# Host-packed weight and input layouts, a transposed first input, and reordered start-up and up-projection matmuls in the two-layer trunk kernel

A Trainium2 kernel in Tile, reviewed for correctness before it was run.

## The reference

~~~python
import jax
import jax.numpy as jnp
from jax import lax
import numpy as np
D_MODEL = 1024
BATCH = 1
SEQ = 256
DEPTH = 2
RWKV_HEADS = 8
RWKV_HEAD_DIM = 64
RWKV_W = RWKV_HEADS * RWKV_HEAD_DIM
DECAY_LORA = 64
ICLR_LORA = 64
GATE_LORA = 128
VRES_LORA = 32
GN_EPS = 64e-5
GMLP_GROUPS = 4
GMLP_W = 512
GMLP_GROUP_DIM = GMLP_W // GMLP_GROUPS
CHUNK = 128
LRU_HEADS = 8
LRU_W = 512
LRU_HEAD_DIM = LRU_W // LRU_HEADS
CONV_WIDTH = 4
LRU_C = 8.0
N_BRANCH = 3
BRANCH_W = 512
D_FF = 2816
LN_EPS = 1e-5
ALPHA = (2 * DEPTH) ** 0.25
BETA = (8 * DEPTH) ** -0.25
OFF_R = 0
OFF_K = OFF_R + RWKV_W
OFF_V = OFF_K + RWKV_W
OFF_W = OFF_V + RWKV_W
OFF_A = OFF_W + DECAY_LORA
OFF_G = OFF_A + ICLR_LORA
RWKV_COLS = OFF_G + GATE_LORA
OFF_GU = RWKV_COLS
OFF_GV = OFF_GU + GMLP_W
OFF_LX = OFF_GV + GMLP_W
OFF_LY = OFF_LX + LRU_W
OFF_GATE = OFF_LY + LRU_W
N_IN = OFF_GATE + N_BRANCH * D_MODEL
kernel_name = 'hybrid_rwkv7_gmlp_rglru_deepnorm'
def layer_norm(x, g, b, eps=LN_EPS):
    xf = x.astype(jnp.float32)
    mu = jnp.mean(xf, -1, keepdims=True)
    var = jnp.mean(jnp.square(xf - mu), -1, keepdims=True)
    y = (xf - mu) * lax.rsqrt(var + eps) * g.astype(jnp.float32) + b.astype(jnp.float32)
    return y.astype(x.dtype)
def swiglu(x, w1, w3, w2):
    return (jax.nn.silu(x @ w1) * (x @ w3)) @ w2
def token_shift(z):
    return jnp.pad(z, ((0, 0), (1, 0), (0, 0)))[:, :-1]
def rwkv7_wkv(r, w, k, v, kk, a):
    B, _, H, N = r.shape
    xs = tuple(jnp.swapaxes(t, 0, 1) for t in (r, w, k, v, kk, a))
    def step(state, inp):
        r_t, w_t, k_t, v_t, kk_t, a_t = inp
        sa = jnp.einsum('bhvk,bhk->bhv', state, -kk_t)
        state = (state * w_t[:, :, None, :]
                 + sa[..., None] * (kk_t * a_t)[:, :, None, :]
                 + v_t[..., None] * k_t[:, :, None, :])
        return state, jnp.einsum('bhvk,bhk->bhv', state, r_t)
    state0 = jnp.zeros((B, H, N, N), jnp.float32)
    _, out = lax.scan(step, state0, xs)
    return jnp.swapaxes(out, 0, 1)
def rwkv7_branch(z, v_first, w0, w2, a0, a2, g2, k_k, k_a, r_k, gn_g, gn_b, vres):
    B, S, _ = z.shape
    f32 = jnp.float32
    heads = lambda t: t.reshape(B, S, RWKV_HEADS, RWKV_HEAD_DIM).astype(f32)
    r = z[..., OFF_R:OFF_K]
    k = z[..., OFF_K:OFF_V]
    v = z[..., OFF_V:OFF_W]
    zw = z[..., OFF_W:OFF_A]
    za = z[..., OFF_A:OFF_G]
    zg = z[..., OFF_G:RWKV_COLS]
    v_raw = v
    if vres is not None:
        v0, v1, v2 = vres
        v = v + (v_first - v) * jax.nn.sigmoid(v0 + (v @ v1) @ v2)
    w_log = -jax.nn.softplus(-(w0 + jnp.tanh(zw) @ w2)) - 0.5
    decay = jnp.exp(-jnp.exp(w_log.astype(f32)))
    a = jax.nn.sigmoid(a0 + za @ a2)
    g = jax.nn.sigmoid(zg) @ g2
    kk = heads(k * k_k)
    kk = kk / jnp.maximum(jnp.linalg.norm(kk, axis=-1, keepdims=True), 1e-12)
    k = k * (1.0 + (a - 1.0) * k_a)
    rh, kh, vh = heads(r), heads(k), heads(v)
    o = rwkv7_wkv(rh, heads(decay), kh, vh, kk, heads(a))
    mu = jnp.mean(o, -1, keepdims=True)
    var = jnp.mean(jnp.square(o - mu), -1, keepdims=True)
    o = ((o - mu) * lax.rsqrt(var + GN_EPS)).reshape(B, S, RWKV_W) * gn_g + gn_b
    bonus = jnp.sum(rh * kh * r_k, -1, keepdims=True) * vh
    o = (o + bonus.reshape(B, S, RWKV_W)) * g
    return o.astype(z.dtype), v_raw
def gmlp_branch(zu, zv, ln_g, ln_b, ws, sb):
    B, S, _ = zu.shape
    u = jax.nn.gelu(zu)
    v = layer_norm(jax.nn.gelu(zv), ln_g, ln_b)
    vc = v.reshape(B, S // CHUNK, CHUNK, GMLP_GROUPS, GMLP_GROUP_DIM)
    mask = jnp.tril(jnp.ones((CHUNK, CHUNK), dtype=bool))
    wm = jnp.where(mask[None], ws, jnp.zeros_like(ws))
    s = jnp.einsum('gts,bcsgd->bctgd', wm, vc) + jnp.swapaxes(sb, 0, 1)[None, None, :, :, None]
    return u * s.reshape(B, S, GMLP_W)
def rglru_branch(zx, zy, conv_w, conv_b, wa, ba, wx, bx, lam):
    B, S, _ = zx.shape
    f32 = jnp.float32
    y = jax.nn.gelu(zy)
    xp = jnp.pad(zx, ((0, 0), (CONV_WIDTH - 1, 0), (0, 0)))
    xc = conv_b + xp[:, 0:S] * conv_w[0]
    for j in range(1, CONV_WIDTH):
        xc = xc + xp[:, j:j + S] * conv_w[j]
    xh = xc.reshape(B, S, LRU_HEADS, LRU_HEAD_DIM)
    rg = jax.nn.sigmoid(jnp.einsum('bshi,hij->bshj', xh, wa) + ba).reshape(B, S, LRU_W)
    ig = jax.nn.sigmoid(jnp.einsum('bshi,hij->bshj', xh, wx) + bx).reshape(B, S, LRU_W)
    log_a = -LRU_C * rg.astype(f32) * jax.nn.softplus(-lam.astype(f32))
    a = jnp.exp(log_a)
    b = jnp.sqrt(-jnp.expm1(2.0 * log_a)) * (ig * xc).astype(f32)
    def combine(left, right):
        a_l, b_l = left
        a_r, b_r = right
        return a_l * a_r, a_r * b_l + b_r
    _, h = lax.associative_scan(combine, (a, b), axis=1)
    return y * h.astype(zx.dtype)
def hybrid_mixer(x, w_in, gate_b, p_branch, w_out, mu, v_first, rwkv_p, vres, gmlp_p, lru_p):
    B, S, _ = x.shape
    z = x @ w_in
    zr = z[..., :RWKV_COLS]
    zr = zr + mu * (token_shift(zr) - zr)
    o_rwkv, v_raw = rwkv7_branch(zr, v_first, *rwkv_p, vres)
    o_gmlp = gmlp_branch(z[..., OFF_GU:OFF_GV], z[..., OFF_GV:OFF_LX], *gmlp_p)
    o_lru = rglru_branch(z[..., OFF_LX:OFF_LY], z[..., OFF_LY:OFF_GATE], *lru_p)
    gates = jax.nn.sigmoid(z[..., OFF_GATE:].reshape(B, S, N_BRANCH, D_MODEL) + gate_b)
    merged = (gates[:, :, 0] * (o_rwkv @ p_branch[0])
              + gates[:, :, 1] * (o_gmlp @ p_branch[1])
              + gates[:, :, 2] * (o_lru @ p_branch[2]))
    return merged @ w_out, v_raw
def setup_inputs(seed: int = 0) -> dict:
    key = jax.random.key(seed)
    ks = iter(jax.random.split(key, 48))
    f32 = jnp.float32
    def nrm(shape, scale):
        return jax.random.normal(next(ks), shape, f32) * scale
    x = nrm((BATCH, SEQ, D_MODEL), 1.0)
    ln_g = 1.0 + nrm((DEPTH, 3, D_MODEL), 0.02)
    ln_b = nrm((DEPTH, 3, D_MODEL), 0.02)
    ffn_w1 = nrm((DEPTH, 2, D_MODEL, D_FF), D_MODEL ** -0.5)
    ffn_w3 = nrm((DEPTH, 2, D_MODEL, D_FF), D_MODEL ** -0.5)
    ffn_w2 = nrm((DEPTH, 2, D_FF, D_MODEL), BETA * D_FF ** -0.5)
    w_in = nrm((DEPTH, D_MODEL, N_IN), D_MODEL ** -0.5)
    gate_b = nrm((DEPTH, N_BRANCH, D_MODEL), 0.02)
    p_branch = nrm((DEPTH, N_BRANCH, BRANCH_W, D_MODEL), BRANCH_W ** -0.5)
    w_out = nrm((DEPTH, D_MODEL, D_MODEL), BETA * D_MODEL ** -0.5)
    rwkv_mu = jax.random.uniform(next(ks), (DEPTH, RWKV_COLS), f32)
    rwkv_w0 = jnp.tile(jnp.linspace(-6.0, -1.0, RWKV_HEAD_DIM, dtype=f32), RWKV_HEADS)[None, :] + nrm((DEPTH, RWKV_W), 0.1)
    rwkv_w2 = nrm((DEPTH, DECAY_LORA, RWKV_W), 0.1 * DECAY_LORA ** -0.5)
    rwkv_a0 = nrm((DEPTH, RWKV_W), 0.1)
    rwkv_a2 = nrm((DEPTH, ICLR_LORA, RWKV_W), 0.5 * ICLR_LORA ** -0.5)
    rwkv_g2 = nrm((DEPTH, GATE_LORA, RWKV_W), GATE_LORA ** -0.5)
    rwkv_k_k = 0.85 + nrm((DEPTH, RWKV_W), 0.05)
    rwkv_k_a = 1.0 + nrm((DEPTH, RWKV_W), 0.05)
    rwkv_r_k = nrm((DEPTH, RWKV_HEADS, RWKV_HEAD_DIM), 0.1)
    rwkv_gn_g = 1.0 + nrm((DEPTH, RWKV_W), 0.02)
    rwkv_gn_b = nrm((DEPTH, RWKV_W), 0.02)
    rwkv_v0 = 1.0 + nrm((DEPTH - 1, RWKV_W), 0.1)
    rwkv_v1 = nrm((DEPTH - 1, RWKV_W, VRES_LORA), RWKV_W ** -0.5)
    rwkv_v2 = nrm((DEPTH - 1, VRES_LORA, RWKV_W), 0.5 * VRES_LORA ** -0.5)
    gmlp_ln_g = 1.0 + nrm((DEPTH, GMLP_W), 0.02)
    gmlp_ln_b = nrm((DEPTH, GMLP_W), 0.02)
    gmlp_ws = nrm((DEPTH, GMLP_GROUPS, CHUNK, CHUNK), CHUNK ** -0.5)
    gmlp_sb = 1.0 + nrm((DEPTH, GMLP_GROUPS, CHUNK), 0.1)
    lru_conv_w = nrm((DEPTH, CONV_WIDTH, LRU_W), CONV_WIDTH ** -0.5)
    lru_conv_b = nrm((DEPTH, LRU_W), 0.02)
    lru_wa = nrm((DEPTH, LRU_HEADS, LRU_HEAD_DIM, LRU_HEAD_DIM), LRU_HEAD_DIM ** -0.5)
    lru_ba = nrm((DEPTH, LRU_HEADS, LRU_HEAD_DIM), 0.02)
    lru_wx = nrm((DEPTH, LRU_HEADS, LRU_HEAD_DIM, LRU_HEAD_DIM), LRU_HEAD_DIM ** -0.5)
    lru_bx = nrm((DEPTH, LRU_HEADS, LRU_HEAD_DIM), 0.02)
    u = jax.random.uniform(next(ks), (DEPTH, LRU_W), f32, 0.9, 0.999)
    s = u ** (1.0 / LRU_C)
    lru_lam = jnp.log(s) - jnp.log1p(-s)
    return {'x': x, 'ln_g': ln_g, 'ln_b': ln_b, 'ffn_w1': ffn_w1, 'ffn_w3': ffn_w3, 'ffn_w2': ffn_w2,
            'w_in': w_in, 'gate_b': gate_b, 'p_branch': p_branch, 'w_out': w_out,
            'rwkv_mu': rwkv_mu, 'rwkv_w0': rwkv_w0, 'rwkv_w2': rwkv_w2, 'rwkv_a0': rwkv_a0, 'rwkv_a2': rwkv_a2,
            'rwkv_g2': rwkv_g2, 'rwkv_k_k': rwkv_k_k, 'rwkv_k_a': rwkv_k_a, 'rwkv_r_k': rwkv_r_k,
            'rwkv_gn_g': rwkv_gn_g, 'rwkv_gn_b': rwkv_gn_b, 'rwkv_v0': rwkv_v0, 'rwkv_v1': rwkv_v1, 'rwkv_v2': rwkv_v2,
            'gmlp_ln_g': gmlp_ln_g, 'gmlp_ln_b': gmlp_ln_b, 'gmlp_ws': gmlp_ws, 'gmlp_sb': gmlp_sb,
            'lru_conv_w': lru_conv_w, 'lru_conv_b': lru_conv_b, 'lru_wa': lru_wa, 'lru_ba': lru_ba,
            'lru_wx': lru_wx, 'lru_bx': lru_bx, 'lru_lam': lru_lam}
def reference(x, ln_g, ln_b, ffn_w1, ffn_w3, ffn_w2, w_in, gate_b, p_branch, w_out,
              rwkv_mu, rwkv_w0, rwkv_w2, rwkv_a0, rwkv_a2, rwkv_g2, rwkv_k_k, rwkv_k_a, rwkv_r_k,
              rwkv_gn_g, rwkv_gn_b, rwkv_v0, rwkv_v1, rwkv_v2,
              gmlp_ln_g, gmlp_ln_b, gmlp_ws, gmlp_sb,
              lru_conv_w, lru_conv_b, lru_wa, lru_ba, lru_wx, lru_bx, lru_lam):
    v_first = None
    for l in range(DEPTH):
        x = layer_norm(ALPHA * x + 0.5 * swiglu(x, ffn_w1[l, 0], ffn_w3[l, 0], ffn_w2[l, 0]), ln_g[l, 0], ln_b[l, 0])
        vres = None if l == 0 else (rwkv_v0[l - 1], rwkv_v1[l - 1], rwkv_v2[l - 1])
        rwkv_p = (rwkv_w0[l], rwkv_w2[l], rwkv_a0[l], rwkv_a2[l], rwkv_g2[l], rwkv_k_k[l], rwkv_k_a[l],
                  rwkv_r_k[l], rwkv_gn_g[l], rwkv_gn_b[l])
        gmlp_p = (gmlp_ln_g[l], gmlp_ln_b[l], gmlp_ws[l], gmlp_sb[l])
        lru_p = (lru_conv_w[l], lru_conv_b[l], lru_wa[l], lru_ba[l], lru_wx[l], lru_bx[l], lru_lam[l])
        y, v_raw = hybrid_mixer(x, w_in[l], gate_b[l], p_branch[l], w_out[l], rwkv_mu[l], v_first,
                                rwkv_p, vres, gmlp_p, lru_p)
        if l == 0:
            v_first = v_raw
        x = layer_norm(ALPHA * x + y, ln_g[l, 1], ln_b[l, 1])
        x = layer_norm(ALPHA * x + 0.5 * swiglu(x, ffn_w1[l, 1], ffn_w3[l, 1], ffn_w2[l, 1]), ln_g[l, 2], ln_b[l, 2])
    return x
_first_inputs = setup_inputs
def setup_inputs(seed=0):
    import zlib
    import numpy as np
    out = dict(_first_inputs(seed))
    spreads = {}
    factors = {'gate_b': 8.0,
     'rwkv_w2': 8.0,
     'rwkv_a0': 8.0,
     'rwkv_k_k': 8.0,
     'rwkv_k_a': 7.39,
     'rwkv_gn_g': 24.269,
     'rwkv_gn_b': 23.543,
     'rwkv_v0': 8.0,
     'rwkv_v1': 4.182,
     'rwkv_v2': 4.102,
     'gmlp_ln_g': 30.556,
     'gmlp_ln_b': 30.458,
     'gmlp_sb': 3.52,
     'lru_conv_b': 4.294,
     'lru_ba': 64.0,
     'lru_bx': 64.0}
    for name, (base, spread) in spreads.items():
        noise = np.random.default_rng([zlib.crc32(name.encode()), seed]).standard_normal(out[name].shape)
        drawn = base * np.exp(spread * noise) if base else spread * noise
        out[name] = jnp.asarray(drawn.astype(out[name].dtype))
    for name, factor in factors.items():
        out[name] = (out[name] * factor).astype(out[name].dtype)
    return out
_narrow_inputs = setup_inputs
def setup_inputs(seed=0):
    out = dict(_narrow_inputs(seed))
    wider = {'lru_wa': 4.83, 'lru_ba': 6.69, 'lru_wx': 4.04, 'lru_bx': 3.5, 'lru_lam': 5.79}
    for name, times in wider.items():
        mean = out[name].mean()
        out[name] = (mean + times * (out[name] - mean)).astype(out[name].dtype)
    return out
_drawn_inputs = setup_inputs
def setup_inputs(seed=0):
    import zlib
    import numpy as np
    out = dict(_drawn_inputs(seed))
    spreads = {}
    factors = {'lru_conv_b': 5.334, 'lru_wx': 2.852, 'lru_bx': 2.707}
    for name, (base, spread) in spreads.items():
        noise = np.random.default_rng([zlib.crc32(name.encode()), seed]).standard_normal(out[name].shape)
        drawn = base * np.exp(spread * noise) if base else spread * noise
        out[name] = jnp.asarray(drawn.astype(out[name].dtype))
    for name, factor in factors.items():
        out[name] = (out[name] * factor).astype(out[name].dtype)
    return out
~~~

## The kernel before

This version passed the check below.

Parts that the change does not touch are left out, as marked.

~~~python
import math
from contextlib import ExitStack
import concourse.bass as bass
import concourse.tile as tile
from concourse import mybir
F32 = mybir.dt.float32
F32R = mybir.dt.float32r
AF = mybir.ActivationFunctionType
ALU = mybir.AluOpType
PSUM = bass.MemoryType.PSUM
P = 128
D = 1024
S = 256
DFF = 2816
NFF = DFF // 256
ALPHA = 4.0 ** 0.25
LN_EPS = 1e-5
GN_EPS = 64e-5
C = 64
NCH = S // C
EH = math.exp(-0.5)
GELU_A = math.sqrt(2.0 / math.pi)
GELU_B = GELU_A * 0.044715
_V = {}
# ... lines 25 to 29 left out
NVEC = _n
FINE = 2
W2BUFS = 6
HBUFS = 3
FHOLD = 3
POOLW = ("w1", "w3")
HPX = 200
FLUSH = (3, 2)
FTAIL = (2, 2)
class Weights:
    def __init__(self, tc, raw, part, ahead, load_ahead):
        self.nc, self.tc = tc.nc, tc
        self.raw, self.part = raw, part
        self.ahead, self.load_ahead = ahead, load_ahead
        self.queue, self.raws, self.parts = [], {}, {}
        self.own_raw = None
        self.nload = self.nconv = self.nused = self.hp = 0
    def add(self, key, ap, own=False, pool=False):
        self.queue.append((key, ap, own, pool))
    def _load(self):
        i = self.nload
        ap = self.queue[i][1]
        raw = self.own_raw if self.queue[i][2] and self.own_raw else self.raw
        t = raw.tile([P, ap.shape[1], ap.shape[2]], F32, tag="raw", name=f"raw{i}", bufs=3)
        self.last_load = self.nc.sync.dma_start(t, ap).ins
        self.raws[i] = t
        self.nload += 1
    def load(self, n):
        for _ in range(n):
            self._load()
    def _convert(self):
        i = self.nconv
        t = self.raws.pop(i)
        shape = [P, t.shape[1], t.shape[2]]
        key, _, own, pool = self.queue[i]
        if own:
            hi, lo = self.place(key, shape)
        else:
            hi = self.part.tile(shape, F32R, tag="whi", name=f"whi{i}")
            lo = self.part.tile(shape, F32R, tag="wlo", name=f"wlo{i}")
        n = shape[1] if i < FINE else 1
        w = shape[1] // n
        for s in range(0, shape[1], w):
            self.last_act = self.nc.scalar.copy(hi[:, s:s + w], t[:, s:s + w]).ins
            eng = self.nc.gpsimd if pool else self.nc.vector
            eng.tensor_tensor(lo[:, s:s + w], t[:, s:s + w], hi[:, s:s + w], ALU.subtract)
        self.parts[key] = (hi, lo)
        self.nconv += 1
    def reach(self, n):
        n = min(n, len(self.queue))
        while self.nconv < n:
            while self.nload < min(self.nconv + self.load_ahead, len(self.queue)):
                self._load()
            with self.tc.high_priority(self.hp):
                self._convert()
    def use(self, key):
        assert self.queue[self.nused][0] == key, (self.queue[self.nused][0], key)
        self.nused += 1
        self.reach(self.nused + self.ahead)
        return self.parts.pop(key)
def flat(t):
    return t.rearrange("p a b -> p (a b)")
class Trunk:
    def __init__(self, tc, ctx, A, ring=8, ahead=4):
        self.tc, self.nc, self.A = tc, tc.nc, A
        nc = self.nc
        self.const = ctx.enter_context(tc.tile_pool(name="const", bufs=1))
        raw = ctx.enter_context(tc.tile_pool(name="raw", bufs=3))
        part = ctx.enter_context(tc.tile_pool(name="part", bufs=ring))
        self.xp = ctx.enter_context(tc.tile_pool(name="xp", bufs=2))
        self.xtp = ctx.enter_context(tc.tile_pool(name="xtp", bufs=1))
        self.tiny = ctx.enter_context(tc.tile_pool(name="tiny", bufs=2))
        self.lay = ctx.enter_context(tc.tile_pool(name="lay", bufs=1))
        self.acc = ctx.enter_context(tc.tile_pool(name="acc", bufs=4, space=PSUM))
        self.mm = ctx.enter_context(tc.tile_pool(name="mm", bufs=4, space=PSUM))
        self.W = Weights(tc, raw, part, ahead, 3)
        self.uid = 0
        self.gelu_tmp = self.last_tanh = None
        self.constants()
    def constants(self):
        nc, const = self.nc, self.const
        def t(name, shape):
            return const.tile(shape, F32, name=name)
        pool = nc.gpsimd
        self.ident = t("ident", [P, P])
        pool.memset(self.ident, 0.0)
        pool.affine_select(out=self.ident, in_=self.ident, compare_op=ALU.not_equal, fill=1.0, base=0,
                           pattern=[[-1, P]], channel_multiplier=1)
        self.mhalf = t("mhalf", [P, 1])
# ... lines 119 to 121 left out
    def mixer_constants(self):
        nc, const = self.nc, self.const
        def t(name, shape):
            return const.tile(shape, F32, name=name)
        pool = nc.gpsimd
        self.identr = const.tile([P, P], F32R, name="identr")
        nc.vector.tensor_copy(self.identr, self.ident)
        self.ones64 = t("ones64", [P, P])
        self.mean64 = t("mean64", [P, P])
# ... lines 131 to 135 left out
        pool.memset(rar, 1.0)
        for rows in (slice(0, 64), slice(64, P)):
            pool.affine_select(out=rar[rows], in_=rar[rows], compare_op=ALU.is_ge, fill=0.0, base=0,
                               pattern=[[0, 3], [1, 64]], channel_multiplier=-1)
# ... lines 140 to 151 left out
                               compare_op=ALU.is_ge, fill=1.0, base=15, pattern=[[0, 1]], channel_multiplier=-1)
        self.hsel = t("hsel", [P, 2])
        pool.memset(self.hsel, 0.0)
        for h in range(4):
            pool.memset(self.hsel[32 * h:32 * h + 32, h % 2:h % 2 + 1], 1.0)
    def n(self, s):
        self.uid += 1
        return f"{s}_{self.uid}"
    def mm3(self, out, a, b, start, stop):
        mm = self.nc.tensor.matmul
        mm(out, a[0], b[0], start=start, stop=False)
        mm(out, a[0], b[1], start=False, stop=False)
        mm(out, a[1], b[0], start=False, stop=stop)
    def split(self, hi, lo, src):
        self.split_ins = (self.nc.scalar.copy(hi, src).ins,
                          self.nc.vector.tensor_tensor(lo, src, hi, ALU.subtract).ins)
    def bank(self, pool, shape, what):
        tag = "acc" if pool is self.acc else "mm"
        return pool.tile(shape, F32, tag=tag, name=self.n(what))
    def ln_affine(self, pool, l, i, tag="lnGB", queue=None, bufs=None):
        nc = self.nc
        gb = []
        for w in ("ln_g", "ln_b"):
            gb.append([])
            for h in range(2):
                t = pool.tile([P, 512], F32, tag=tag, name=self.n(w), bufs=bufs)
                (queue or nc.gpsimd).dma_start(t, self.A[w][l, i, h * 512:h * 512 + 512].partition_broadcast(P))
                gb[-1].append(t)
        return gb
    def ln(self, pool, x, ps, gb, out=None):
        with self.tc.high_priority(HPX):
            return self.ln_(pool, x, ps, gb, out)
    def ln_(self, pool, x, ps, gb, out):
        nc, tiny = self.nc, self.tiny
        G, B = gb
        s = [pool.tile([P, 512], F32, tag="m", name=self.n("s")) for _ in range(2)]
        st = tiny.tile([P, 2, 6], F32, tag="st", name=self.n("st"))
        for h in range(2):
            c = slice(h * 512, h * 512 + 512)
            nc.vector.scalar_tensor_tensor(s[h], x[:, c], ALPHA, ps[h], ALU.mult, ALU.add)
            nc.vector.bn_stats(st[:, h, :], s[h])
        mv = tiny.tile([P, 2], F32, tag="mv", name=self.n("mv"))
        nc.vector.bn_aggr(mv, st)
        rs = self.rstd(mv[:, 1:2], LN_EPS)
        y = self.xp.tile([P, D], F32, tag="x", name=self.n("x"))
        for h in range(2):
            c = slice(h * 512, h * 512 + 512)
            nc.vector.scalar_tensor_tensor(s[h], s[h], mv[:, 0:1], G[h], ALU.subtract, ALU.mult)
            nc.vector.scalar_tensor_tensor(y[:, c], s[h], rs, B[h], ALU.mult, ALU.add)
            if out is not None:
                nc.sync.dma_start(out[:, c], y[:, c])
        return y
    def silu_table(self):
        with ExitStack() as order:
            if self.last_tanh is not None:
                order.enter_context(self.tc.issue_after(self.last_tanh))
            self.nc.scalar.activation(self.tiny.tile([P, 1], F32, tag="ve", name=self.n("silu")), self.phalf, AF.Silu)
    def rstd(self, var, eps):
        ve = self.tiny.tile([P, 1], F32, tag="ve", name=self.n("ve"))
        self.nc.vector.tensor_scalar_add(ve, var, eps)
        rs = self.tiny.tile([P, 1], F32, tag="rs", name=self.n("rs"))
        self.nc.gpsimd.tensor_tensor(rs, ve, self.mhalf, ALU.pow)
        return rs
    def new_xT(self):
        self.xT2 = self.xtp.tile([P, 2, 8, S], F32R, tag="xT", name=self.n("xT"))
        self.xT = self.xT2[:, 0], self.xT2[:, 1]
    def x_transposes(self, x, tt, q):
        nc = self.nc
        hi, lo = self.xT
        with self.tc.high_priority(HPX):
            ps = self.bank(self.acc, [P, 4, P], "tr")
            for i in range(4):
                k = 4 * q + i
                last = nc.tensor.transpose(ps[:, i, :], x[:, k * P:(k + 1) * P], self.ident)
            sl = (slice(None), slice(4 * q, 4 * q + 4), slice(tt * P, (tt + 1) * P))
            self.split(hi[sl], lo[sl], ps)
        return last.ins
    def behind(self, transposes, products, cuts):
        n = len(products)
        for f in products[:n - cuts[0]]:
            f()
        with self.tc.issue_after(transposes(0)):
            for f in products[n - cuts[0]:n - cuts[1]]:
                f()
        with self.tc.issue_after(transposes(1)):
            for f in products[n - cuts[1]:]:
                f()
    def token_major(self, out, ws, tt, c0, ks=range(8)):
        for k in ks:
            self.mm3(out[:, c0:c0 + 256], [t[:, k, tt * P:(tt + 1) * P] for t in self.xT],
                     [t[:, k % 4, :] for t in ws[k // 4]], k == 0, k == 7)
    def feature_major(self, out, ws):
        for m in range(2):
            self.feature_half(out, ws, m)
    def feature_half(self, out, ws, m):
        for k in range(8):
            self.mm3(out[:, m, :], [t[:, k % 4, m * P:(m + 1) * P] for t in ws[k // 4]],
                     [t[:, k, :] for t in self.xT], k == 0, k == 7)
    def feature_wide(self, out, ws, m):
        mm = self.nc.tensor.matmul
        for k in range(8):
            hi, lo = (t[:, k % 4, m * P:(m + 1) * P] for t in ws[k // 4])
            mm(out, hi, self.xT2[:, :, k, :], start=k == 0, stop=False)
            mm(out[:, 0, :], lo, self.xT[0][:, k, :], start=False, stop=k == 7)
    def queue_block(self, key, w, c0, pool=False):
        for q in range(2):
            self.W.add(key + (q,), w[:, 4 * q:4 * q + 4, c0:c0 + 256], pool=pool)
    def use_block(self, *key):
        return [self.W.use(key + (q,)) for q in range(2)]
    NTM = 1
    HOLD = FHOLD
    def queue_ffn(self, l, f):
        A = self.A
        w1 = A['ffn_w1'][l, f].rearrange("(k p) n -> p k n", p=P)
        w3 = A['ffn_w3'][l, f].rearrange("(k p) n -> p k n", p=P)
        w2 = A['ffn_w2'][l, f].rearrange("(k p) n -> p k n", p=P)
        def down(j):
            for k in range(2):
                self.W.add((l, f, 'w2', j, k), w2[:, 2 * j + k:2 * j + k + 1, :], own=True)
        for w, nm in ((w1, 'w1'), (w3, 'w3')):
            for j in range(self.NTM):
                self.queue_block((l, f, nm, j), w, j * 256, pool=f == 1 and nm in POOLW)
        d = 0
        for j in range(self.NTM, NFF):
            self.queue_block((l, f, 'w1', j), w1, j * 256)
            self.queue_block((l, f, 'w3', j), w3, j * 256)
            if j > self.NTM and d < NFF - self.HOLD:
                down(d)
                d += 1
# ... lines 281 to 283 left out
    def ffn(self, l, f, x, flush, out=None, between=None):
        nc, W, NTM, HOLD = self.nc, self.W, self.NTM, self.HOLD
        with ExitStack() as ctx:
            tp = ctx.enter_context(self.tc.tile_pool(name=self.n("ffn"), bufs=2))
            xT = self.xT
            W.place = lambda key, shape: tuple(tp.tile(shape, F32R, tag=f"w2{i}", name=self.n("w2"), bufs=W2BUFS) for i in range(2))
            W.own_raw, W.load_ahead = tp, LOADS + 2
            g, acc = {}, {}
            self.silu_table()
            def gate(h1, h3):
                w = h1.shape[1]
                gf = tp.tile([P, w], F32, tag="gf", name=self.n("gf"))
                sl = tp.tile([P, w], F32, tag="sl", name=self.n("sl"))
                nc.scalar.activation(sl, h1, AF.Silu)
                nc.vector.scalar_tensor_tensor(gf, sl, 0.5, h3, ALU.mult, ALU.mult)
                return gf
            def gtile(j):
                g[j] = tuple(tp.tile([P, 2, S], F32R, tag=f"g{i}", name=self.n(f"g{i}"), bufs=HOLD + 1) for i in range(2))
            def up(j):
                h = []
                gtile(j)
                for nm in ('w1', 'w3'):
                    ws = self.use_block(l, f, nm, j)
                    t = tp.tile([P, 2, S], F32, tag="h", name=self.n("h"), bufs=HBUFS)
                    h.append(t)
                    for m in range(2):
                        b = self.bank(self.mm, [P, 2, S], nm)
                        self.feature_wide(b, ws, m)
                        with self.tc.high_priority(HPX):
                            nc.vector.tensor_reduce(t[:, m, :], b.rearrange("p a s -> p s a"), mybir.AxisListType.X, ALU.add)
                            if nm == 'w3' and j == NFF - 1:
                                self.split(g[j][0][:, m, :], g[j][1][:, m, :], gate(h[0][:, m, :], t[:, m, :]))
                if j < NFF - 1:
                    gf = gate(*[flat(t) for t in h])
                    self.split(flat(g[j][0]), flat(g[j][1]), gf)
            def down(j, ws, tt, hs=(0, 1), ks=(0, 1)):
                if not acc:
                    for t in range(2):
                        for h in range(2):
                            acc[t, h] = self.bank(self.acc, [P, 512], "dn")
                for h in hs:
                    for k in ks:
                        self.mm3(acc[tt, h], [t[:, k, tt * P:(tt + 1) * P] for t in g[j]],
                                 [t[:, 0, h * 512:(h + 1) * 512] for t in ws[k]], j == 0 and k == 0, j == NFF - 1 and k == 1)
            def use_down(j):
                return [W.use((l, f, 'w2', j, k)) for k in range(2)]
            first = [(nm, [self.use_block(l, f, nm, j) for j in range(NTM)]) for nm in ('w1', 'w3')]
            gfs = []
            for tt in range(2):
                ps = []
                for nm, blocks in first:
                    b = self.bank(self.mm, [P, NTM * 256], nm + "t")
                    ps.append(b)
                    for j in range(NTM):
                        if tt == 0 and (nm, j) == ('w3', NTM - 1):
                            self.behind(flush, [lambda k=k: self.token_major(b, blocks[j], tt, j * 256, [k]) for k in range(8)], FLUSH)
                        else:
                            self.token_major(b, blocks[j], tt, j * 256)
                gfs.append(gate(*ps))
            for j in range(NTM):
                gtile(j)
            def gtrans(tt):
                ps = self.bank(self.acc, [P, 2 * NTM, P], "gtr")
                for i in range(2 * NTM):
                    nc.tensor.transpose(ps[:, i, :], gfs[tt][:, i * P:(i + 1) * P], self.ident)
                for j in range(NTM):
                    self.split(*[t[:, :, tt * P:(tt + 1) * P] for t in g[j]], ps[:, 2 * j:2 * j + 2, :])
            d = 0
            for j in range(NTM, NFF):
                up(j)
                if j == NFF // 2:
                    with self.tc.issue_after(W.last_load):
                        gb = self.ln_affine(tp, l, 2 * f, queue=nc.sync, bufs=4)
                        if between:
                            between()
                if j == NTM:
                    gtrans(0)
                    gtrans(1)
                if j > NTM and d < NFF - HOLD:
                    ws = use_down(d)
                    down(d, ws, 0)
                    down(d, ws, 1)
                    d += 1
            last = []
            while d < NFF:
                last.append((d, use_down(d)))
                d += 1
            ys = []
            for tt in range(2):
                products = [lambda j=j, ws=ws, h=h, k=k: down(j, ws, tt, (h,), (k,)) for part in (last[:-1], last[-1:])
                            for h in range(2) for j, ws in part for k in range(2)]
                if tt and out is None:
                    self.new_xT()
                    self.behind(lambda q: self.x_transposes(ys[0], 0, q), products, FTAIL)
                else:
                    for f in products:
                        f()
                ys.append(self.ln(tp, x[tt], [acc[tt, 0], acc[tt, 1]], gb,
                                  None if out is None else out[tt * P:(tt + 1) * P, :]))
            W.own_raw, W.load_ahead = None, LOADS
            return ys
def layer_constants(T, l):
# ... lines 386 to 389 left out
    def small(shape, what, bufs=None):
        return T.lay.tile(shape, F32, tag=what, name=T.n(what), bufs=bufs)
    def load(what, shape, src):
        t = small(shape, what)
        nc.sync.dma_start(t, src)
        return t
    self.vecs = load("vecs", [P, NVEC], A['vecs'][l])
    self.w2a2 = load("w2a2", [P, 512], A['wsm'][l, :, 0:512])
    self.g2 = load("g2", [P, 512], A['wsm'][l, :, 512:1024])
    self.bd = [load(f"bd{i}", [P, 4, P], A['bd'][l, :, i, :].rearrange("p (a b) -> p a b", a=4)) for i in range(3)]
    self.gG = load("gG", [P, 512], A['gmlp_ln_g'][l].partition_broadcast(P))
    self.gB = load("gB", [P, 512], A['gmlp_ln_b'][l].partition_broadcast(P))
    if l:
        self.v1 = load("v1", [P, 4, 32], A['rwkv_v1'][l - 1].rearrange("(c p) n -> p c n", p=P))
        self.v2 = load("v2", [32, 512], A['rwkv_v2'][l - 1])
    self.wm = self.bd[2]
    nc.gpsimd.affine_select(out=self.wm, in_=self.wm, compare_op=ALU.is_ge, fill=0.0, base=0,
# ... lines 407 to 422 left out
    v.tensor_tensor(e, nl, lam, ALU.min)
    with T.tc.issue_after(T.W.last_act):
        nc.scalar.activation(e, e, AF.Exp)
    v.tensor_scalar_add(s, e, 2.0)
# ... lines 427 to 437 left out
    v.scalar_tensor_tensor(self.sp8, z, 2.0, nl, ALU.mult, ALU.add)
    v.tensor_scalar_mul(self.sp8n, self.sp8, -4.0)
    v.tensor_scalar_mul(self.sp8, self.sp8, 4.0)
    return self
class Mixer:
    def __init__(self, T, l, x, flush, final):
        self.T, self.l, self.x, self.flush, self.final = T, l, x, flush, final
        self.nc, self.A = T.nc, T.A
        self.__dict__.update(T.layer.__dict__)
    @staticmethod
    def queue(T, l):
        A = T.A
        w = A['w_in'][l].rearrange("(k p) n -> p k n", p=P)
        pb = A['p_branch'][l]
        def z(*blocks):
            for b in blocks:
                T.queue_block((l, 'z', b), w, b * 256)
        def p(b, j):
            T.W.add((l, 'p', b, j), pb[b].rearrange("(k p) n -> p k n", p=P)[:, :, j * 256:(j + 1) * 256])
        z(9, 10)
        for what, *i in beside(l):
            if what == "z":
                z(ZBLOCKS[i[0]])
            elif what == "zu" and i[0] == 0:
                z(7, 8)
            elif what == "lx":
                z(11 + i[0])
            elif what == "ly":
                z(13 + i[0])
            elif what == "g":
                z(15 + 4 * i[0] + i[1])
# ... lines 469 to 484 left out
    def mt(self, shape, what, dt=F32):
        return self.mp.tile(shape, dt, tag="m", name=self.T.n(what))
    def small(self, shape, what, dt=F32, bufs=None):
        return self.sp.tile(shape, dt, tag=what, name=self.T.n(what), bufs=bufs)
    def acc(self, shape, what):
        return self.T.bank(self.T.acc, shape, what)
    def mm(self, shape, what):
        return self.T.bank(self.T.mm, shape, what)
    def per_head(self, q, w):
        ps = self.acc([P, 4, 2], "ph")
        for i in range(4):
            self.nc.tensor.matmul(ps[:, i, :], q[:, i * P:(i + 1) * P], w[:, 0:P:64], start=True, stop=True)
        return ps
    def by_channels(self, s):
# ... lines 499 to 501 left out
        hi, lo = (T.tiny.tile([P, 8, 1], dt, tag=w, name=T.n(w)) for w, dt in (("sh", F32R), ("sl", F32)))
        s3 = s.rearrange("p (a b) -> p a b", b=1)
        nc.scalar.copy(wide[0], s3.to_broadcast([P, 8, 64]))
        nc.vector.tensor_copy(hi, s3)
        nc.vector.tensor_tensor(lo, s3, hi, ALU.subtract)
        nc.vector.tensor_copy(wide[1], lo.to_broadcast([P, 8, 64]))
        for i in range(4):
            for q, t in enumerate(wide):
                nc.tensor.matmul(flat(ps)[:, i * P:(i + 1) * P], flat(t)[:, i * P:(i + 1) * P], T.identr, start=q == 0, stop=q == 1)
        return ps
    def run(self):
# ... lines 513 to 515 left out
        with ExitStack() as ctx:
            self.mp = ctx.enter_context(T.tc.tile_pool(name=T.n("mix"), bufs=MSLOTS))
            self.sp = ctx.enter_context(T.tc.tile_pool(name=T.n("mixs"), bufs=1))
# ... lines 519 to 521 left out
            self.k, self.r = ([self.mt([P, 2, S], w) for _ in range(2)] for w in "kr")
            self.v = [self.mt([P, 2, S], "v") for _ in range(2)] if l else T.v_first
            chain, filler = self.rwkv(), self.others()
            debt = 0.0
# ... lines 526 to 548 left out
    def place(self, key, shape):
        if key[2] == 4:
            return [self.sp.tile(shape, F32R, tag="arv", name=self.T.n("wo"), bufs=2) for _ in range(2)]
        if key[2] < 7:
            t = self.sp.tile([P, 2, D], F32R, tag="sc", name=self.T.n("wo"), bufs=2)
            return t[:, 0:1], t[:, 1:2]
        return [self.sp.tile(shape, F32R, tag="b4", name=self.T.n("wo"), bufs=2) for _ in range(2)]
# ... lines 556 to 560 left out
    ZUS = 24 * 0.109
# ... lines 562 to 569 left out
    def rwkv(self):
# ... lines 571 to 588 left out
        def decay(u):
            P_, Pi = Ps[u], Pis[u] = self.mt([P, 8, C + 1], "P"), self.mt([P, 512], "Pi")
            L = self.mt([P, 512], "L")
# ... lines 592 to 597 left out
        def prepare(u):
# ... lines 599 to 603 left out
            n2 = T.tiny.tile([P, 8], F32, tag="n2", name=T.n("n2"))
# ... lines 605 to 616 left out
            A_ = ARV[u] = self.sp.tile([P, 8, 3, C], F32, tag="arv", name=T.n("arv"), bufs=2)
            B_ = BK[u] = self.sp.tile([P, 8, 2, C], F32, tag="b4", name=T.n("bk"), bufs=2)
# ... lines 619 to 674 left out
        def scores(u):
            SC[u] = self.sp.tile([P, 16, P], F32, tag="sc", name=T.n("sc"), bufs=2)
# ... lines 677 to 692 left out
            for ct in range(2):
# ... lines 694 to 705 left out
                vs = T.tiny.tile([P, 8], F32, tag="vs", name=T.n("vs"))
# ... lines 707 to 713 left out
        def invert():
# ... lines 715 to 717 left out
            X = self.mt([P, 16, 32], "X")
# ... lines 719 to 721 left out
            UT = self.mt([P, 2, 16, 16], "UT")
# ... lines 723 to 725 left out
            UB = self.mt([P, 16, 32], "UB")
# ... lines 727 to 733 left out
            E = X
# ... lines 735 to 754 left out
            R = self.sp.tile([P, 16, 64], F32, tag="b4", name=T.n("R"), bufs=2)
# ... lines 756 to 763 left out
            Y = self.mt([P, 16, 32], "Y")
# ... lines 765 to 851 left out
        def post(u):
# ... lines 853 to 862 left out
            ve = T.tiny.tile([P, 8], F32, tag="n2", name=T.n("gv"))
# ... lines 864 to 907 left out
    def gelu2(self, ps, out):
# ... lines 909 to 913 left out
        nc.vector.scalar_tensor_tensor(out, q, 1.0, ps, ALU.add, ALU.mult)
    def token_block(self, blocks, tt, what):
        ps = self.mm([P, 512], what)
        for i, ws in enumerate(blocks):
# ... lines 918 to 933 left out
    def gmlp(self):
        T, nc, tiny = self.T, self.nc, self.T.tiny
        v = nc.vector
        og = [self.mp.tile([P, 2, S], F32R, tag="m", name=T.n("ogT")) for i in range(4)]
# ... lines 938 to 940 left out
        for tt in range(2):
# ... lines 942 to 947 left out
            st = tiny.tile([P, 6], F32, tag="st", name=T.n("gst"))
            v.bn_stats(st, g)
            mv = tiny.tile([P, 2], F32, tag="mv", name=T.n("gmv"))
# ... lines 951 to 1028 left out
    def lru_y(self, u):
        T, nc = self.T, self.nc
        y = self.mt([P, 2, S], "yg")
        hi, lo = (self.mp.tile([P, 2, S], F32R, tag="m", name=T.n("olT")) for i in range(2))
# ... lines 1033 to 1051 left out
    def others(self):
# ... lines 1053 to 1059 left out
        for what, *i in beside(l):
# ... lines 1061 to 1077 left out
            elif what == "g":
                gates[tuple(i)] = g = self.mt([P, 2, S], "gate")
                yield from self.gate(*i, g)
            else:
                b, j = i
                g, o = gates.pop((b, j)), self.og if b == 1 else self.ol
                ps = self.project(b, j, [lambda k, q=q: o[q][k // 2][:, k % 2, :] for q in range(2)])
                v.scalar_tensor_tensor(flat(g), flat(g), 1.0, flat(ps), ALU.add, ALU.mult)
                if self.merged[j] is None:
                    self.merged[j] = g
                else:
                    v.tensor_tensor(flat(self.merged[j]), flat(self.merged[j]), flat(g), ALU.add)
                yield self.ZUS
        self.gate0 = [gates[0, j] for j in range(4)]
    def finish(self, gb):
        T, nc = self.T, self.nc
        v = nc.vector
        oo = [lambda k, i=i: self.o[i][k // 2][:, k % 2, :] for i in range(2)]
        mg = []
        for j in range(4):
# ... lines 1098 to 1101 left out
            hi, lo = (self.mp.tile([P, 2, S], F32R, tag="m", name=T.n("mg")) for i in range(2))
            nc.scalar.activation(flat(hi), flat(g), AF.Copy, scale=0.5)
            v.scalar_tensor_tensor(flat(lo), flat(g), 0.5, flat(hi), ALU.mult, ALU.subtract)
            mg.append((hi, lo))
        T.W.reach(T.W.nused + 8)
        acc = {(t, h): self.acc([P, 512], "wo") for t in range(2) for h in range(2)}
        def out(k, w, tt, hs=(0, 1)):
            for h in hs:
                T.mm3(acc[tt, h], [m[:, k % 2, tt * P:(tt + 1) * P] for m in mg[k // 2]],
                      [t[:, 0, h * 512:(h + 1) * 512] for t in w], k == 0, k == 7)
        HOLD = WOHOLD
        last = []
        for k in range(8):
            w = T.W.use((self.l, 'o', k))
            if k < 8 - HOLD:
                out(k, w, 0)
                out(k, w, 1)
            else:
                last.append((k, w))
        ys = []
        for tt in range(2):
            products = [lambda k=k, w=w, h=h: out(k, w, tt, (h,)) for h in range(2) for k, w in last]
            if tt and not self.final:
                T.new_xT()
                T.behind(lambda q: T.x_transposes(ys[0], 0, q), products, WOTAIL)
            else:
                for f in products:
                    f()
            ys.append(T.ln(self.mp, self.x[tt], [acc[tt, 0], acc[tt, 1]], gb))
        return ys
ZBLOCKS = dict(z6=6, k0=2, k1=3, v0=4, v1=5, r0=0, r1=1)
TUNE = [
    dict(beside="z,z6 g,1,1 z,k1 z,k0 z,r0 z,v0 z,v1 z,r1 zu,0 g,1,3 zu,1 sp,0 lx,0 g,1,0 lx,1 sp,1 g,1,2 ot,0 lg,0 ot,1 lg,1 g,2,2 ls ly,0 ly,1 g,2,0 p,1,1 p,2,2 p,1,2 p,1,0 p,1,3 p,2,0 g,2,3 p,2,3 g,0,1 g,0,3 g,0,2 g,2,1 g,0,0 p,2,1",
         prep=0.576, inv=1.515, step=1.301, post=1.885, hp=500, hpw=0),
    dict(beside="z,z6 z,r0 z,v0 z,k0 z,v1 z,k1 z,r1 lx,0 g,1,1 g,1,0 g,1,3 lx,1 zu,0 zu,1 sp,0 sp,1 g,1,2 ot,0 lg,0 ot,1 lg,1 ls ly,0 g,2,0 p,1,0 p,1,1 g,2,3 g,2,1 p,1,2 ly,1 p,1,3 g,0,1 g,2,2 p,2,2 p,2,1 g,0,3 g,0,2 g,0,0 p,2,3 p,2,0",
         prep=0.422, inv=1.541, step=2.205, post=0.326, hp=100, hpw=0),
]
def beside(l):
    for s in TUNE[l]["beside"].split():
        what, *i = s.split(",")
        yield [what] + [int(n) if n.isdigit() else n for n in i]
MSLOTS = 26
WOHOLD = 6
WOTAIL = (4, 3)
RING = 5
AHEAD = 4
LOADS = 3
WARM = (9, 3, 3)
def trunk_kernel(tc, A, out, subs=None):
    with ExitStack() as ctx:
        T = Trunk(tc, ctx, A, RING, AHEAD)
        nc = T.nc
        subs = subs or [(l, i) for l in range(2) for i in range(3)]
        for l, i in subs:
            if i == 1:
                Mixer.queue(T, l)
            else:
                T.queue_ffn(l, i // 2)
        T.silu_table()
        x = [T.xp.tile([P, D], F32, tag="x", name=f"x{tt}") for tt in range(2)]
        for q in range(2):
            nc.sync.dma_start(x[0][:, q * 512:q * 512 + 512], A['x'][0, :P, q * 512:q * 512 + 512])
            T.W.load(1)
        T.W.load(LOADS - 2)
        nc.sync.dma_start(x[1], A['x'][0, P:])
        T.new_xT()
        ps = T.bank(T.acc, [P, 4, P], "warm")
        for n in range(3):
            with ExitStack() as order:
                if n:
                    order.enter_context(tc.issue_after(last))
                for i in range(WARM[n]):
                    nc.tensor.transpose(ps[:, i % 4, :], T.ident, T.ident)
            if n < 2:
                last = T.x_transposes(x[0], 0, n)
                with tc.issue_after(T.split_ins[0]), tc.issue_after(T.split_ins[1]):
                    T.W.reach(n + 1)
        T.v_first = [T.const.tile([P, 2, S], F32, name=f"v_first{u}") for u in range(2)]
        T.W.reach(AHEAD)
        T.mixer_constants()
        def constants(l):
            T.layer = layer_constants(T, l)
        if subs[0][1] == 1:
            constants(subs[0][0])
        for n, (l, i) in enumerate(subs):
            flush = lambda q, t=x[1]: T.x_transposes(t, 1, q)
            if i == 1:
                x = Mixer(T, l, x, flush, n == len(subs) - 1).run()
                if n == len(subs) - 1:
                    for tt in range(2):
                        nc.sync.dma_start(out[0, tt * P:(tt + 1) * P, :], x[tt])
            else:
                x = T.ffn(l, i // 2, x, flush, out[0] if n == len(subs) - 1 else None,
                          (lambda l=l: constants(l)) if i == 0 else None)
def pack(a):
    import numpy as np
    def cols(v):
        return v.reshape(v.shape[0], -1, P).transpose(0, 2, 1)
    d = a['x'].dtype
    depth = a['rwkv_mu'].shape[0]
    v0 = np.concatenate([np.zeros_like(a['rwkv_w0'][:1]), a['rwkv_v0']], 0)
    by = dict(mu=a['rwkv_mu'], w0=a['rwkv_w0'], a0=a['rwkv_a0'], k_k=a['rwkv_k_k'], k_a=a['rwkv_k_a'],
              r_k=a['rwkv_r_k'].reshape(depth, -1), gn_g=a['rwkv_gn_g'], gn_b=a['rwkv_gn_b'], v0=v0,
              conv_w=a['lru_conv_w'].reshape(depth, -1), conv_b=a['lru_conv_b'], ba=a['lru_ba'].reshape(depth, -1),
              bx=a['lru_bx'].reshape(depth, -1), lam=a['lru_lam'], gate_b=a['gate_b'].reshape(depth, -1),
              sb=a['gmlp_sb'].reshape(depth, -1))
    vecs = np.concatenate([cols(by[n]) for n in _V], 2)
    wsm = np.concatenate([np.concatenate([a['rwkv_w2'], a['rwkv_a2']], 1), a['rwkv_g2']], 2)
    bd = np.zeros((depth, P, 3, 512), d)
    for i, w in ((0, a['lru_wa']), (1, a['lru_wx'])):
        for h in range(8):
            o = 64 * (h % 2)
            bd[:, o:o + 64, i, 64 * h:64 * h + 64] = w[:, h]
    bd[:, :, 2] = a['gmlp_ws'].transpose(0, 3, 1, 2).reshape(depth, P, 512)
    big = ('x', 'ln_g', 'ln_b', 'ffn_w1', 'ffn_w3', 'ffn_w2', 'w_in', 'p_branch', 'w_out', 'rwkv_v1', 'rwkv_v2',
           'gmlp_ln_g', 'gmlp_ln_b')
    r = {n: a[n] for n in big}
    r.update(vecs=vecs, wsm=wsm, bd=bd)
    return {n: np.ascontiguousarray(t) for n, t in r.items()}
def kernel(**inputs):
    import numpy as _np
    import concourse.bacc as _bacc
    import concourse.tile as _tile
    from concourse import mybir as _mybir
    from concourse.bass_utils import run_bass_kernel_spmd as _run
    nc = _bacc.Bacc("TRN2", target_bir_lowering=False, num_devices=1)
    arrays, args = {}, {}
    for name, a in pack({n: _np.asarray(a) for n, a in inputs.items()}).items():
        arrays[f"in_{name}_dram"] = a
        args[name] = nc.dram_tensor(f"in_{name}_dram", a.shape, _mybir.dt.from_np(a.dtype), kind="ExternalInput").ap()
    shape = inputs['x'].shape
    out = nc.dram_tensor("out_0_dram", shape, F32, kind="ExternalOutput").ap()
    with _tile.TileContext(nc, schedule_with_timeline_sim=True) as tc:
        trunk_kernel(tc, args, out)
    r = _run(nc, [arrays], core_ids=[0])
    return r.results[0]["out_0_dram"]
~~~

## The change

The change shortens the start of the kernel and makes weight loads contiguous. The host packs `ffn_w1`, `ffn_w3`, `w_in` and `p_branch` into pieces of 128 x 4 x 256. It also supplies a transposed copy of `x`, so the first feed-forward block needs no PE transposes of `x`, and the token-major `x` is loaded later for the residual. The first products are issued in the order in which their inputs arrive, with warming transposes between them. `feature_wide` runs all high-part products before the low-part ones, and `w2` loads are queued behind the latest shared weight load.

~~~diff
--- before.py
+++ after.py
@@ -41,18 +41,25 @@
         self.nc, self.tc = tc.nc, tc
         self.raw, self.part = raw, part
         self.ahead, self.load_ahead = ahead, load_ahead
         self.queue, self.raws, self.parts = [], {}, {}
-        self.own_raw = None
+        self.own_raw = self.last_shared = None
         self.nload = self.nconv = self.nused = self.hp = 0
     def add(self, key, ap, own=False, pool=False):
         self.queue.append((key, ap, own, pool))
     def _load(self):
         i = self.nload
         ap = self.queue[i][1]
         raw = self.own_raw if self.queue[i][2] and self.own_raw else self.raw
         t = raw.tile([P, ap.shape[1], ap.shape[2]], F32, tag="raw", name=f"raw{i}", bufs=3)
-        self.last_load = self.nc.sync.dma_start(t, ap).ins
+        w = ap.shape[1] // (2 if i == 0 else 1)
+        for s in range(0, ap.shape[1], w):
+            with ExitStack() as order:
+                if raw is not self.raw and self.last_shared is not None:
+                    order.enter_context(self.tc.issue_after(self.last_shared))
+                self.last_load = self.nc.sync.dma_start(t[:, s:s + w], ap[:, s:s + w]).ins
+        if raw is self.raw:
+            self.last_shared = self.last_load
         self.raws[i] = t
         self.nload += 1
     def load(self, n):
         for _ in range(n):
@@ -160,9 +167,9 @@
     def mm3(self, out, a, b, start, stop):
         mm = self.nc.tensor.matmul
         mm(out, a[0], b[0], start=start, stop=False)
         mm(out, a[0], b[1], start=False, stop=False)
-        mm(out, a[1], b[0], start=False, stop=stop)
+        self.last_mm = mm(out, a[1], b[0], start=False, stop=stop).ins
     def split(self, hi, lo, src):
         self.split_ins = (self.nc.scalar.copy(hi, src).ins,
                           self.nc.vector.tensor_tensor(lo, src, hi, ALU.subtract).ins)
     def bank(self, pool, shape, what):
@@ -248,23 +255,23 @@
             self.mm3(out[:, m, :], [t[:, k % 4, m * P:(m + 1) * P] for t in ws[k // 4]],
                      [t[:, k, :] for t in self.xT], k == 0, k == 7)
     def feature_wide(self, out, ws, m):
         mm = self.nc.tensor.matmul
+        parts = [[t[:, k % 4, m * P:(m + 1) * P] for k in range(8) for t in ws[k // 4][i:i + 1]] for i in range(2)]
         for k in range(8):
-            hi, lo = (t[:, k % 4, m * P:(m + 1) * P] for t in ws[k // 4])
-            mm(out, hi, self.xT2[:, :, k, :], start=k == 0, stop=False)
-            mm(out[:, 0, :], lo, self.xT[0][:, k, :], start=False, stop=k == 7)
+            mm(out, parts[0][k], self.xT2[:, :, k, :], start=k == 0, stop=False)
+        for k in range(8):
+            mm(out[:, 0, :], parts[1][k], self.xT[0][:, k, :], start=False, stop=k == 7)
     def queue_block(self, key, w, c0, pool=False):
         for q in range(2):
-            self.W.add(key + (q,), w[:, 4 * q:4 * q + 4, c0:c0 + 256], pool=pool)
+            self.W.add(key + (q,), w[c0 // 256, q], pool=pool)
     def use_block(self, *key):
         return [self.W.use(key + (q,)) for q in range(2)]
     NTM = 1
     HOLD = FHOLD
     def queue_ffn(self, l, f):
         A = self.A
-        w1 = A['ffn_w1'][l, f].rearrange("(k p) n -> p k n", p=P)
-        w3 = A['ffn_w3'][l, f].rearrange("(k p) n -> p k n", p=P)
+        w1, w3 = A['ffn_w1'][l, f], A['ffn_w3'][l, f]
         w2 = A['ffn_w2'][l, f].rearrange("(k p) n -> p k n", p=P)
         def down(j):
             for k in range(2):
                 self.W.add((l, f, 'w2', j, k), w2[:, 2 * j + k:2 * j + k + 1, :], own=True)
@@ -327,12 +334,30 @@
                                  [t[:, 0, h * 512:(h + 1) * 512] for t in ws[k]], j == 0 and k == 0, j == NFF - 1 and k == 1)
             def use_down(j):
                 return [W.use((l, f, 'w2', j, k)) for k in range(2)]
             first = [(nm, [self.use_block(l, f, nm, j) for j in range(NTM)]) for nm in ('w1', 'w3')]
-            gfs = []
+            gfs, hs = [], {}
+            if flush is None:
+                steps = {'w1': ((0, 0, 2), (0, 2, 4), (1, 0, 4), (0, 4, 8), (1, 4, 8)), 'w3': ((0, 0, 8), (1, 0, 8))}
+                last = None
+                for nm, blocks in first:
+                    for tt in range(2):
+                        hs[tt, nm] = self.bank(self.mm, [P, NTM * 256], nm + "t")
+                    for n, (tt, k0, k1) in enumerate(steps[nm]):
+                        with ExitStack() as order:
+                            if last is not None:
+                                order.enter_context(self.tc.issue_after(last))
+                            self.token_major(hs[tt, nm], blocks[0], tt, 0, range(k0, k1))
+                        last = self.last_mm
+                        if nm == 'w1' and n == 0:
+                            with self.tc.issue_after(last):
+                                last = self.warm(WARM[1])
             for tt in range(2):
                 ps = []
                 for nm, blocks in first:
+                    if flush is None:
+                        ps.append(hs[tt, nm])
+                        continue
                     b = self.bank(self.mm, [P, NTM * 256], nm + "t")
                     ps.append(b)
                     for j in range(NTM):
                         if tt == 0 and (nm, j) == ('w3', NTM - 1):
@@ -446,15 +471,15 @@
         self.__dict__.update(T.layer.__dict__)
     @staticmethod
     def queue(T, l):
         A = T.A
-        w = A['w_in'][l].rearrange("(k p) n -> p k n", p=P)
+        w = A['w_in'][l]
         pb = A['p_branch'][l]
         def z(*blocks):
             for b in blocks:
                 T.queue_block((l, 'z', b), w, b * 256)
         def p(b, j):
-            T.W.add((l, 'p', b, j), pb[b].rearrange("(k p) n -> p k n", p=P)[:, :, j * 256:(j + 1) * 256])
+            T.W.add((l, 'p', b, j), pb[b, j])
         z(9, 10)
         for what, *i in beside(l):
             if what == "z":
                 z(ZBLOCKS[i[0]])
@@ -1145,9 +1170,9 @@
 WOTAIL = (4, 3)
 RING = 5
 AHEAD = 4
 LOADS = 3
-WARM = (9, 3, 3)
+WARM = (15, 9)
 def trunk_kernel(tc, A, out, subs=None):
     with ExitStack() as ctx:
         T = Trunk(tc, ctx, A, RING, AHEAD)
         nc = T.nc
@@ -1157,43 +1182,60 @@
                 Mixer.queue(T, l)
             else:
                 T.queue_ffn(l, i // 2)
         T.silu_table()
-        x = [T.xp.tile([P, D], F32, tag="x", name=f"x{tt}") for tt in range(2)]
-        for q in range(2):
-            nc.sync.dma_start(x[0][:, q * 512:q * 512 + 512], A['x'][0, :P, q * 512:q * 512 + 512])
-            T.W.load(1)
+        T.new_xT()
+        xt = [T.xp.tile([P, 8, P], F32, tag="x", name=f"xt{tt}") for tt in range(2)]
+        def load_x(tt, q):
+            k = slice(4 * q, 4 * q + 4)
+            nc.sync.dma_start(xt[tt][:, k], A['xt'][tt, q])
+        def split_x(tt, q):
+            sl = (slice(None), slice(4 * q, 4 * q + 4), slice(tt * P, (tt + 1) * P))
+            T.split(T.xT[0][sl], T.xT[1][sl], xt[tt][:, sl[1]])
+        load_x(0, 0)
+        T.W.load(1)
+        load_x(1, 0)
+        load_x(0, 1)
+        T.W.load(1)
+        load_x(1, 1)
         T.W.load(LOADS - 2)
-        nc.sync.dma_start(x[1], A['x'][0, P:])
-        T.new_xT()
+        def warm(n):
+            for i in range(n):
+                last = nc.tensor.transpose(ps[:, i % 4, :], T.ident, T.ident)
+            return last.ins
         ps = T.bank(T.acc, [P, 4, P], "warm")
-        for n in range(3):
-            with ExitStack() as order:
-                if n:
-                    order.enter_context(tc.issue_after(last))
-                for i in range(WARM[n]):
-                    nc.tensor.transpose(ps[:, i % 4, :], T.ident, T.ident)
-            if n < 2:
-                last = T.x_transposes(x[0], 0, n)
-                with tc.issue_after(T.split_ins[0]), tc.issue_after(T.split_ins[1]):
-                    T.W.reach(n + 1)
+        T.warm = warm
+        warm(WARM[0])
+        split_x(0, 0)
+        T.W.reach(1)
+        split_x(1, 0)
+        split_x(0, 1)
+        T.W.reach(2)
+        split_x(1, 1)
+        x = []
+        def load_tokens():
+            for tt in range(2):
+                x.append(T.xp.tile([P, D], F32, tag="x", name=f"x{tt}"))
+                nc.sync.dma_start(x[tt], A['x'][0, tt * P:(tt + 1) * P])
         T.v_first = [T.const.tile([P, 2, S], F32, name=f"v_first{u}") for u in range(2)]
         T.W.reach(AHEAD)
         T.mixer_constants()
         def constants(l):
             T.layer = layer_constants(T, l)
-        if subs[0][1] == 1:
-            constants(subs[0][0])
+        def between(l):
+            if not x:
+                load_tokens()
+            constants(l)
         for n, (l, i) in enumerate(subs):
-            flush = lambda q, t=x[1]: T.x_transposes(t, 1, q)
+            flush = (lambda q, t=x[1]: T.x_transposes(t, 1, q)) if x else None
             if i == 1:
                 x = Mixer(T, l, x, flush, n == len(subs) - 1).run()
                 if n == len(subs) - 1:
                     for tt in range(2):
                         nc.sync.dma_start(out[0, tt * P:(tt + 1) * P, :], x[tt])
             else:
                 x = T.ffn(l, i // 2, x, flush, out[0] if n == len(subs) - 1 else None,
-                          (lambda l=l: constants(l)) if i == 0 else None)
+                          (lambda l=l: between(l)) if i == 0 else None)
 def pack(a):
     import numpy as np
     def cols(v):
         return v.reshape(v.shape[0], -1, P).transpose(0, 2, 1)
@@ -1214,9 +1256,18 @@
             bd[:, o:o + 64, i, 64 * h:64 * h + 64] = w[:, h]
     bd[:, :, 2] = a['gmlp_ws'].transpose(0, 3, 1, 2).reshape(depth, P, 512)
     big = ('x', 'ln_g', 'ln_b', 'ffn_w1', 'ffn_w3', 'ffn_w2', 'w_in', 'p_branch', 'w_out', 'rwkv_v1', 'rwkv_v2',
            'gmlp_ln_g', 'gmlp_ln_b')
+    def pieces(w):
+        s, (m, n) = w.shape[:-2], w.shape[-2:]
+        w = w.reshape(s + (m // 512, 4, P, n // 256, 256))
+        i = len(s)
+        return w.transpose(tuple(range(i)) + (i + 3, i, i + 2, i + 1, i + 4))
     r = {n: a[n] for n in big}
+    r['xt'] = a['x'].reshape(2, P, 2, 4, P).transpose(0, 2, 4, 3, 1)
+    for n in ('ffn_w1', 'ffn_w3', 'w_in'):
+        r[n] = pieces(a[n])
+    r['p_branch'] = pieces(a['p_branch'])[:, :, :, 0]
     r.update(vecs=vecs, wsm=wsm, bd=bd)
     return {n: np.ascontiguousarray(t) for n, t in r.items()}
 def kernel(**inputs):
     import numpy as _np
~~~

## The check

The check is the build for the chip, then a run in the instruction-level simulator with its race detector on. The run must end, and the outputs must be finite and agree with the reference within bounds. The ways it can end:

A. it passes
B. a data race: two accesses to the same memory (SBUF, PSUM or DRAM) that nothing orders, a PSUM bank conflict among them
C. a semaphore race: a wait that different increments can meet, or an increment or clear that is not ordered with a wait and can change what the wait sees
D. deadlock or hang: instructions wait on each other for ever, whether the build finds the cycle, the simulator stops, or the run times out
E. NaN or inf turns up in an output or on the way
F. wrong values: finite, but they differ from the reference by more than the check allows
G. a read of memory that was never written or still holds another tile's data, or an access out of bounds
H. the build refuses the kernel: no space, an operand or instruction that the hardware rules do not allow, or a check of the builder such as low-precision accumulation
I. the chip stops the program with an error

## The review, before the run

**Packed layouts.** `pieces` reshapes `[.., m, n]` to `(m//512, 4, P, n//256, 256)` and transposes to `(n//256, m//512, P, 4, 256)`. `w[c0 // 256, q]` is therefore `[128, 4, 256]`, with row `(4q+kk)*128+p`, the same element the old `"(k p) n -> p k n"` slice gave. Column blocks divide evenly: 2816/256 = 11 and 6912/256 = 27. `p_branch` has m = 512, so `[:, :, :, 0]` drops a size-1 axis and `pb[b, j]` is `[128, 4, 256]`.

**Transposed input.** `x.reshape(2, P, 2, 4, P).transpose(0, 2, 4, 3, 1)` gives `[tt, q, p, kk, t]`. `load_x` writes k = 4q..4q+3 of `xt[tt]`. `split_x` writes the matching `[P, 4, 128]` region of `xT`. The four calls cover both token halves and all eight k, so `token_major` and `feature_wide` read no unwritten part of `xT`.

**The late `x` list.** `ffn` is called with the empty list, and `flush` is None because `x` is empty. `load_tokens` appends to that same list, since the variable is rebound only after `ffn` returns. `between` runs at `j == NFF // 2` = 5, before `self.ln(tp, x[tt], ...)`. In layer 1 `x` is non-empty, so nothing is reloaded.

**`xp` slots (2).** The order is xt0, xt1, x0, x1, y0, y1. x0 waits for the xt0 splits, which finish early. y0 needs x0 free, and x0's last reads are the two `scalar_tensor_tensor` operations before y is written. There is no cycle.

**PSUM banks.** `hs` takes four `mm` tiles, which is the whole pool; `acc` holds the other four banks. Each accumulation group has its own bank, so a `start` in one clears no other group's bits. For tt=0 the w1 steps run k 0-1, 2-3, 4-7; for tt=1 they run 0-3, 4-7. Each group has one start at k=0 and one stop at k=7. The interposed `self.warm(WARM[1])` writes the separate `acc` bank "warm". No other `acc` tile appears in the shown code before that call, and `gtr` and `dn` tiles come later. The `mm` banks are released by the two gates, which do not depend on `up`.

**`feature_wide`.** `ws[k // 4][i:i + 1]` slices the `(hi, lo)` tuple, so `parts[0]` is hi and `parts[1]` is lo. The k=0 hi matmul starts the full `[P, 2, S]` bank. All low products then accumulate on written columns of half 0. No matmul that writes half 1 carries a stop, but that was true before. Only the fp32 summation order changes.

**Weight loads.** Item 0 is two DMAs of two rows each. Every other item has `w = ap.shape[1]`, one DMA, including the size-1 `w2` pieces.

**The new load edge.** A `w2` load follows `last_shared`, always a lower queue index. The `w2` for d = j-2 sits behind w3 of j. That shared load needs the conversion three shared items back. That conversion needs a ring slot (RING = 5) held by products of block j-2. Those products do not wait for `down(j-2)`. `g` has 4 slots, so g(j) needs only down(j-4). The tail `w2` loads follow w3 of j=10 and wait on no mixer load. No cycle appears.

**PE order at the start.** The chain through `last` needs only items 0-3 and the four splits. Conversions 5-7 wait for ring slots that these products release, as before.

**Operand rules.** In `split_x`, `split` now reads SBUF for both VectorE inputs. Both start at partition 0, which meets the same-quadrant rule on the Trainium skill's page "VectorE: DVE Perf Modes". `last_mm` relies on `matmul` returning an object with `.ins`, as `transpose` and `dma_start` do.

**Least trusted.** The added edge on `w2` loads deserves the least trust. It joins two raw pools with separate slot counts, and a slot cycle would stop the build. The omitted lines of `Mixer.queue` come next, in case they used the old rearranged `w`.

Chances: A 90%, B 1%, C 1%, D 3%, E 0.5%, F 2%, G 1%, H 1%, I 0.5%.

Forecast: A

## The result

The version passed the check. It also gave the right result on a Trainium2 chip.

## Which parts matter

Each of these was run through the same check:

- the change without its part at lines 45 to 54 (from `self.own_raw = None`) of the kernel before: passed the check
- the change without its part at lines 164 to 258 (from `mm(out, a[1], b[0], start=False, stop=stop)`) of the kernel before: was refused by the build ("IndexError: slice (Some(0), Some(4), None) for dimension 1 is out of range [0, 2] for [11, 2, 128, 4, 256] /   line 1285, in kernel: trunk_kernel(tc, args, out) /   line 1183, in trunk_kernel: T.queue_ffn(l, i // 2)")

## Why

The full change passed the check and gave the right result on a Trainium2 chip. The reasons below come from the code; the two partial runs settle two of them.

**Packed weights.** `pieces` splits a row index into `(m // 512, 4, P)` and moves the axes with `(i + 3, i, i + 2, i + 1, i + 4)`. Row `(4q + kk) * 128 + p` therefore lands at `[q, p, kk]`, which `w[c0 // 256, q]` hands to the loader as `[128, 4, 256]`. The consumers still read `t[:, k % 4, ...]` from `ws[k // 4]`, so they see the old values.

The run without the part at lines 164 to 258 kept the old index in `queue_block`. The build refused it with a shape of `[11, 2, 128, 4, 256]`, so host packing and `queue_block` must change together. That refusal came while weights were being queued, so it tells nothing about `last_mm` or about the new order in `feature_wide`. Swapping the two size-4 and size-128 axes on the host, without changing the consumers, would have given a wrong shape or wrong rows; not run.

**First input.** Four `split_x` calls cover both token halves and all eight k of `xT`. Each reads the region of `xt[tt]` that `load_x` filled, and Tile orders the two by the tile. Leaving out one call would leave part of `xT` unwritten; not run.

**Accumulation groups.** `hs` takes four `mm` banks, one for each group. `token_major` derives its flags from k itself, `k == 0, k == 7`, not from the ends of `ks`. The steps `(0, 0, 2), (0, 2, 4), ... (0, 4, 8)` therefore start the group once. Flags taken from each range would have restarted the sum at k = 2 and lost the earlier products; not run.

The warming transposes between steps write `ps`, the "warm" tile of the `acc` pool, which is another bank.

**Up-projection order.** In `feature_wide` the hi loop comes first, and its `start=k == 0` covers the whole `[P, 2, S]` output. The lo loop then adds into `out[:, 0, :]` with `start=False`. With the loops exchanged and the flags kept, the hi start would discard the lo sums, because a start clears the written-bits of the bank. That slip was not run.

**Late token load.** `load_tokens` appends to the list that `ffn` received as `x`. `between` calls it at `j == NFF // 2`, and `x[tt]` is first read in the later call to `self.ln`. The two "x" slots pass from xt0 and xt1 to x0 and x1, then to y0 and y1. The earlier holder's last read never needs the later tile.

**New load edge.** A `w2` load waits to be issued after `last_shared`, which has a lower queue index on the same queue. The run without lines 45 to 54, which hold this edge and the split of item 0, also passed. Neither is needed to pass the check, and the full run shows that the edge closes no cycle.

**Not settled.** No run isolates `feature_wide`, the `flush is None` steps or the start-up order. The gain in time is not shown. A `subs` list that begins with the mixer would find `T.layer` unset and `x` empty, and one that begins with the second feed-forward block would never load `x`; not run.

## On a chip

The stated chip run was right, so the question is closed for that run. A simulator pass alone leaves open what the chip holds in PSUM before the kernel starts: the Trainium skill's page "PSUM — Partial Sum Buffer" says that within a process written-bits and data persist from earlier kernels. The groups in the changed code each begin with a start flag, so by the code they do not depend on that state.

## The review in hindsight

The forecast was right. Two of its steps bear directly on the values: the index arithmetic for the packed arrays, and the count of one start and one stop for each group, which holds because the flags in `token_major` follow k whatever range is passed. The refusal message of the second partial run confirms the five-axis shape that the review had derived.

The review placed least trust in the added edge on `w2` loads and traced it: `w2` for d = j-2 stands behind w3 of j, whose load needs ring slots freed by products of block j-2. The full run passed with the edge, so the conclusion that no cycle appears held; no run tests the separate steps of the trace.

One gap did not affect the check. The review followed only the default `subs`. The new code builds `flush` from `x` and removes `if subs[0][1] == 1:` with its early call to `constants`, so the `subs` argument no longer serves a list that starts with the mixer.

## What to carry to other kernels

When the host repacks an array, write out the index map once and compare it with each place that slices the array; here a consumer left on the old index was refused by the build. When an accumulation is cut into steps or its loops are reordered, check that the start flag is on the first matmul of the whole group, and that no other start falls in the same bank and 32-partition quadrant before the group is complete. When an ordering edge is added between loads from two pools, trace which slots each load needs; a run with and without the edge then tells whether the outcome of the check depends on it.
